# Transformer block: RWKV branch, top-k sparse attention, gated merge, feed-forward

A Trainium2 kernel in Tile, and a series of changes to it. Each change is traced through the code, then its result is given.

The kernel handles 1024 tokens in two halves of 512. Every fp32 operand of an `mm3` product is split into a rounded high part and a remainder, and `mm3` sums three matmul products per output in one PSUM bank. `psA` gives three PSUM banks to `acc` and `psM` gives five to `mix`. Long products are Python generators: a foreground phase such as `rwkv` calls `pump(n)`, which advances the generators queued in `fill` by n matmul units, and `run_over` turns a negative yield into such a call. Intermediate results pass through DRAM tiles such as `d_rw`, `d_g` and `d_h`, and tracked dependencies and slot releases order DMA queues, TensorE, ScalarE, VectorE and GpSimd.

## The inputs

The reference program's inputs, by name, type and shape:

~~~text
x: float32 [1, 1024, 1024]
norm1_g: float32 [1024]
w_in: float32 [1024, 5960]
tshift_mu: float32 [1792]
w_decay_up: float32 [64, 512]
w0: float32 [512]
a_up: float32 [64, 512]
a0: float32 [512]
g_up: float32 [128, 512]
k_k: float32 [512]
k_a: float32 [512]
r_k: float32 [8, 64]
lnx_g: float32 [512]
lnx_b: float32 [512]
w_o_rwkv: float32 [512, 1024]
w_o_att: float32 [512, 1024]
w_out: float32 [1024, 1024]
norm2_g: float32 [1024]
w_ffn_in: float32 [1024, 5632]
w_ffn_out: float32 [2816, 1024]
normf_g: float32 [1024]
~~~

## The kernel

This version passes the check below. Parts that the changes do not touch are left out, as marked.

~~~python
import math
from collections import deque
from contextlib import ExitStack, nullcontext
import numpy as np
import concourse.bass as bass
import concourse.tile as tile
from concourse import mybir
from concourse._compat import with_exitstack
F32 = mybir.dt.float32
F32R = mybir.dt.float32r
BF16 = mybir.dt.bfloat16
I32 = mybir.dt.int32
I16 = mybir.dt.int16
U16 = mybir.dt.uint16
I8 = mybir.dt.int8
AF = mybir.ActivationFunctionType
ALU = mybir.AluOpType
AX = mybir.AxisListType
D = 1024
S = 1024
HT = 512
NFF = 22
GROUPS = [(0, 8), (8, 8), (16, 6)]
TOPK = 256
C1 = math.exp(-0.5)
NEG = -3.0e38
BIG = 1.0e30
CT_R, CT_K, CT_V, CT_WA, CT_GD = 0, 4, 8, 12, 13
CT_Q, CT_AK, CT_AV = 14, 18, 22
CT_IQ, CT_IK = 26, 30
CT_GA, CT_GB = 31, 39
NCT = 47
P_N1, P_N2, P_NF, P_MU, P_W0, P_A0, P_KK, P_KA, P_LG, P_LB, P_RK = 0, 8, 16, 24, 38, 42, 46, 50, 54, 58, 62
NPAR = 66
K_ID, K_ONE, K_CAUS = range(3)
@with_exitstack
def block_kernel(ctx: ExitStack, tc: tile.TileContext, ins: dict, outT: bass.AP, stop=None, dbg=None):
    nc = tc.nc
    V, A, G, T, SY = nc.vector, nc.scalar, nc.gpsimd, nc.tensor, nc.sync
    cp = ctx.enter_context(tc.tile_pool(name="cp", bufs=1))
    wp = ctx.enter_context(tc.tile_pool(name="wp", bufs=2))
    tp = ctx.enter_context(tc.tile_pool(name="tp", bufs=4))
    dp = ctx.enter_context(tc.tile_pool(name="dp", bufs=1, space=bass.MemoryType.DRAM))
    psA = ctx.enter_context(tc.tile_pool(name="psA", bufs=3, space=bass.MemoryType.PSUM))
    psM = ctx.enter_context(tc.tile_pool(name="psM", bufs=5, space=bass.MemoryType.PSUM))
    par = cp.tile([128, NPAR], F32, name="par")
    omu = cp.tile([128, 14], F32, name="omu")
    rsk = cp.tile([128, 2, 4], F32, name="rsk")
    kc = cp.tile([128, 2, 128], F32, name="kc")
    state = cp.tile([128, 4, 64], F32, tag="S", name="S", bufs=2)
# ... lines 51 to 54 left out
    hb = cp.tile([128, 16], F32, name="hb")
# ... lines 56 to 58 left out
    mhalf = cp.tile([128, 16], F32, name="mhalf")
    V.memset(mhalf, -0.5)
    widx = cp.tile([128, 8, 8], F32, name="widx")
    halo = cp.tile([128, 14], F32, name="halo")
    smp = ctx.enter_context(tc.tile_pool(name="smp", bufs=1, side="right"))
    smp.tile([128, 48], F32, name="edge")
    def scratch(name, shape):
        return [dp.tile(shape, F32, name=f"{name}{h}") for h in range(2)]
    d_rw = {ct: dp.tile([n, 128, S], F32, name=f"d_rw{ct}")
# ... lines 68 to 77 left out
    d_s = dp.tile([4, 2, HT], F32, name="d_s")
    d_bs = [dp.tile([2, 4, 256], F32, name=f"d_bs{q}") for q in range(4)]
    d_n = [dp.tile([64, 32, 32], F32, name=f"d_n{q}") for q in range(4)]
    d_w = [dp.tile([64, 32, 32], F32, name=f"d_w{q}") for q in range(4)]
    def acc():
        return psA.tile([128, HT], F32, tag="acc", name="acc")
    def mix():
        return psM.tile([128, HT], F32, tag="mix", name="mix")
    def tmp():
        return tp.tile([128, HT], F32, tag="tmp", name="tmp")
    def split(hi, lo, x):
        A.activation(hi, x, AF.Copy)
        V.tensor_tensor(lo, x, hi.bitcast(F32), op=ALU.subtract)
    wq = [SY]
    def raw_weights(src, nk=8):
        st = wp.tile([128, nk, 128], F32, tag="wst", name="wst", bufs=3)
        wq[0].dma_start(st, src)
        return st
    def weights(src, nk=8, rush=True, st=None, pool=None):
        with tc.high_priority() if rush else nullcontext():
            if st is None:
                st = raw_weights(src, nk)
            hi, lo = ((pool or wp).tile([128, nk, 128], F32R, tag=tag, name=tag, bufs=8 if pool else None)
                      for tag in ("whi", "wlo"))
            split(hi, lo, st)
        return hi, lo
    def mm3(ps, w, act, nk=8, wk=0, ak=0, tok=None):
        whi, wlo = w
        ahi, alo = act
        tok = slice(0, HT) if tok is None else tok
        for k in range(nk):
            T.matmul(ps, whi[:, wk + k, :], ahi[:, ak + k, tok], start=k == 0, stop=False)
            T.matmul(ps, whi[:, wk + k, :], alo[:, ak + k, tok], start=False, stop=False)
            if k % 2:
                yield 4
        for k in range(nk):
            T.matmul(ps, wlo[:, wk + k, :], ahi[:, ak + k, tok], start=False, stop=k == nk - 1)
            if k % 4 == 3 or k == nk - 1:
                yield k % 4 + 1
    fill = deque()
    credit = [0]
    def pump(n):
        credit[0] += n
        while credit[0] > 0 and fill:
            try:
                credit[0] -= abs(next(fill[0]))
            except StopIteration:
                fill.popleft()
        if not fill:
            credit[0] = 0
    beside = [None]
    def ticks(n, m):
        for i in range(m):
            pump(n * (i + 1) // m - n * i // m)
            next(beside[0], None)
    def run(*gens):
        for g in gens:
            for _ in g:
                pass
    def run_over(gen):
        for n in gen:
            if n < 0:
                pump(-n)
# ... lines 141 to 157 left out
    def act_tiles(pool, tag, tags=None):
        hi, lo = ((tags or (f"{tag}hi", f"{tag}lo"))[i] for i in range(2))
        return (pool.tile([128, 8, HT], F32R, tag=hi, name=f"{tag}hi"),
                pool.tile([128, 8, HT], F32R, tag=lo, name=f"{tag}lo"))
    def opened(side, name, **kw):
        stack = ExitStack()
        return stack, stack.enter_context(tc.tile_pool(name=name, bufs=1, side=side, reuse_waits="tile", **kw))
    class Rms:
        def __init__(self, h, tok=slice(0, HT)):
            self.h, self.tok, self.n = h, tok, (tok.stop - tok.start) // 128
            self.acc = tp.tile([128, HT], F32, tag="sacc", name="sacc", bufs=2)
        def add(self, k):
            n = 128 * self.n
            if k == 0:
                A.activation(self.acc[:, :n], self.h[:, 0, self.tok], AF.Square)
            else:
                sq = tmp()
                A.activation(sq[:, :n], self.h[:, k, self.tok], AF.Square)
                V.tensor_tensor(self.acc[:, :n], self.acc[:, :n], sq[:, :n], op=ALU.add)
        def columns(self, rs2=None):
            ss, n = mix(), self.n
            for t in range(n):
                T.matmul(ss[:, 2 * t:2 * t + 2], self.acc[:, t * 128:(t + 1) * 128], ones[:, 0:2],
                         start=True, stop=True)
            rs = cp.tile([128, 4], F32, tag="rs", name="rs", bufs=1)
            V.tensor_scalar(rs[:, :n], ss[:, 0:2 * n:2], 1.0 / D, 1e-6, op0=ALU.mult, op1=ALU.add)
            if rs2 is None:
                rs2 = cp.tile([128, 4], F32, tag="rs2", name="rs2", bufs=1)
            G.tensor_tensor(rs2[:, :n], rs[:, :n], mhalf[:, :n], op=ALU.pow)
            self.rs2 = rs2
        def spread(self):
            rb = mix()
            for t in range(self.n):
                T.matmul(rb[:, t * 128:(t + 1) * 128], self.rs2[:, t:t + 1].to_broadcast([128, 128]), ident,
                         start=True, stop=True)
            return rb[:, :128 * self.n]
        def row(self):
            rb = self.spread()
            row = tp.tile([128, HT], F32, tag="sacc", name="row", bufs=2)
            A.activation(row, rb, AF.Copy)
            return row
    def gsplit(hi, lo, x, gcol):
        g = par[:, gcol:gcol + 1]
        A.activation(hi, x, AF.Copy, scale=g)
        V.scalar_tensor_tensor(lo, x, g, hi.bitcast(F32), op0=ALU.mult, op1=ALU.subtract)
    def load_x(half, h, js):
        src = ins["xT"][:, half * HT:(half + 1) * HT].rearrange("(k p) t -> p k t", p=128)
        for j in js:
            SY.dma_start(h[:, j, :], src[:, j, :])
    rows = [None, None]
    def proj(ct, us, out, off=0):
        w = weights(ins["w_in"][ct])
        for half, u in enumerate(us):
            ps = acc()
            o = off if half == 0 else 0
            yield from mm3(ps[:, :HT - o], w, u, tok=slice(o, HT))
            out(half, ps)
    def stage(pool, dt=F32):
        return pool.tile([128, 2, HT], dt, tag="stg", name="stg", bufs=2)
    def shifted(st, half, ct, x):
        mu = par[:, P_MU + ct:P_MU + ct + 1]
        s, y = st[:, half, :], tmp()
        V.tensor_tensor(y, x, rows[half], op=ALU.mult)
        A.activation(s, y, AF.Copy, scale=omu[:, ct:ct + 1])
        V.scalar_tensor_tensor(s[:, 1:], y[:, :HT - 1], mu, s[:, 1:], op0=ALU.mult, op1=ALU.add)
        if half == 0:
            V.tensor_copy(halo[:, ct:ct + 1], y[:, HT - 1:HT])
        else:
            V.scalar_tensor_tensor(s[:, 0:1], halo[:, ct:ct + 1], mu, s[:, 0:1], op0=ALU.mult, op1=ALU.add)
    def proj_rwkv(us, pj, groups):
        for g0, n in groups:
            for j in range(n):
                st = stage(pj)
                yield from proj(g0 + j, us, lambda half, ps: shifted(st, half, g0 + j, ps))
                SY.dma_start(d_rw[g0][j], st.rearrange("p h t -> p (h t)"))
    def rope_a(cs, ps, half, off=0, scale=1.0):
        n, t0 = HT - off, half * HT + off
        ab = tmp(), tmp()
        for i in range(2):
            V.scalar_tensor_tensor(ab[i][:, :n], ps[:, :n], scale, cs[:, i, t0:t0 + n], op0=ALU.mult, op1=ALU.mult)
        return ab
    def rope_b(cs, ps, ab, pj, dst, half, off=0, scale=1.0):
        n, t0 = HT - off, half * HT + off
        for i, op in ((1, ALU.subtract), (0, ALU.add)):
            u, d = tmp(), ab[1 - i]
            V.scalar_tensor_tensor(u[:, :n], ps[:, :n], scale, cs[:, i, t0:t0 + n], op0=ALU.mult, op1=ALU.mult)
            V.tensor_tensor(d[:, :n], d[:, :n], u[:, :n], op=op)
            st = stage(pj, F32R)
            split(st[:, 0, :n], st[:, 1, :n], d[:, :n])
            for rows_, d in dst:
                SY.dma_start(d[:, :, :, off:].rearrange("i h (p s) t -> s (h p) i t", s=2)[1 - i],
                             st[rows_, :, :n].bitcast(F32))
    def proj_rope(ct, us, pj, cs, dst, scale=1.0, off=0):
        wa, wb = weights(ins["w_in"][ct]), weights(ins["w_in"][ct + 1])
        for half, u in enumerate(us):
            o = off if half == 0 else 0
            ps = acc()
            yield from mm3(ps[:, :HT - o], wa, u, tok=slice(o, HT))
            ab = rope_a(cs, ps, half, o, scale)
            ps = acc()
            yield from mm3(ps[:, :HT - o], wb, u, tok=slice(o, HT))
            rope_b(cs, ps, ab, pj, dst(half), half, o, scale)
    def rope_one(cs, x, half):
        c = slice(half * HT, (half + 1) * HT)
        dst, s = tmp(), tmp()
        A.activation(s[0:32, :], x[32:64, :], AF.Copy, scale=-1.0)
        A.activation(s[32:64, :], x[0:32, :], AF.Copy)
        V.tensor_tensor(dst[0:64, :], x[0:64, :], cs[0:64, 0, c], op=ALU.mult)
        V.tensor_tensor(s[0:64, :], s[0:64, :], cs[0:64, 1, c], op=ALU.mult)
        V.tensor_tensor(dst[0:64, :], dst[0:64, :], s[0:64, :], op=ALU.add)
        return dst
    def first(us, xp, pj, cp2, cs):
        hs = [xp[half].tile([128, 8, HT], F32, tag=f"h{half}", name="h") for half in range(2)]
        st0 = raw_weights(ins["w_in"][CT_IK])
        load_x(0, hs[0], range(2))
        st1 = raw_weights(ins["w_in"][CT_WA])
        load_x(0, hs[0], range(2, 8))
        load_x(1, hs[1], range(8))
        SY.dma_start(cs, ins["rope"])
        ws = [weights(None, st=st, rush=False) for st in (st0, st1)]
        sqs, raws = [], []
        for half, h in enumerate(hs):
            for k in range(8):
                gsplit(us[half][0][:, k, :], us[half][1][:, k, :], h[:, k, :], P_N1 + k)
            sqs.append(Rms(h))
            for k in range(8):
                sqs[half].add(k)
            uhi, ulo = us[half]
            pss = [acc(), acc()]
            for k in range(8):
                for (whi, _), ps in zip(ws, pss):
                    T.matmul(ps, whi[:, k, :], uhi[:, k, :], start=k == 0, stop=False)
                    T.matmul(ps, whi[:, k, :], ulo[:, k, :], start=False, stop=False)
            for (_, wlo), ps in zip(ws, pss):
                for k in range(8):
                    T.matmul(ps, wlo[:, k, :], uhi[:, k, :], start=False, stop=k == 7)
            raw = cp2.tile([128, HT], F32, tag=f"raw{half}", name="raw")
            A.activation(raw, pss[0], AF.Copy)
            wa = cp2.tile([128, HT], F32, tag=f"wa{half}", name="wa")
            A.activation(wa, pss[1], AF.Copy)
            raws.append((raw, wa))
        def scale(half):
            rows[half] = sqs[half].row()
            for i in range(2):
                c = cs[:, i, half * HT:(half + 1) * HT]
                V.tensor_tensor(c, c, rows[half], op=ALU.mult)
        def rest():
            st = stage(pj)
            for half in range(2):
                shifted(st, half, CT_WA, raws[half][1])
            SY.dma_start(d_rw[CT_WA][0], st.rearrange("p h t -> p (h t)"))
            for half in range(2):
                ik = rope_one(cs, raws[half][0], half)
                kst = stage(pj, F32R)
                split(kst[0:64, 0, :], kst[0:64, 1, :], ik[0:64, :])
                for i in range(2):
                    SY.dma_start(d_ik[half].rearrange("c (p s) t -> s p c t", s=2)[i],
                                 kst[32 * i:32 * i + 32, :, :].bitcast(F32))
        return sqs, scale, rest, raws
    def proj_iq(us, pj, cs, between, sqs, scale, rest, raws):
        off = 256
        sqs[0].columns(rsk[:, 0, :])
        wa = weights(ins["w_in"][CT_IQ], rush=False)
        psa = [mix(), mix()]
        yield from mm3(psa[0][:, :HT - off], wa, us[0], tok=slice(off, HT))
        sqs[1].columns(rsk[:, 1, :])
        yield from mm3(psa[1], wa, us[1])
        wb = weights(ins["w_in"][CT_IQ + 1])
        for half, o in enumerate((off, 0)):
            ps = acc()
            yield from mm3(ps[:, :HT - o], wb, us[half], tok=slice(o, HT))
            scale(half)
            rope_b(cs, ps, rope_a(cs, psa[half], half, o), pj, [(slice(0, 128), d_iq[half][:, 0:4])], half, o)
        rest()
        yield from between
        yield from proj_rope(CT_IQ + 2, us, pj, cs, lambda half: [(slice(0, 128), d_iq[half][:, 4:8])], off=off)
        for half in range(2):
            pt = mix()
            for t in range(4):
                T.transpose(pt[:, t * 128:(t + 1) * 128], raws[half][0][:, t * 128:(t + 1) * 128], ident)
            for t in range(4):
                V.tensor_scalar(widx[:, 4 * half + t, :], pt[:, t * 128 + 64:t * 128 + 72], rsk[:, half, t:t + 1],
                                64 ** -0.5 * 8 ** -0.5, op0=ALU.mult, op1=ALU.mult)
            yield 4
    def proj_v(us, pj):
        def flip(raw, half, j):
            pt = mix()
            for t in range(4):
                T.transpose(pt[:, t * 128:(t + 1) * 128], raw[:, t * 128:(t + 1) * 128], ident)
            st = stage(pj)
            for t in range(4):
                A.activation(st[:, 0, t * 128:(t + 1) * 128], pt[:, t * 128:(t + 1) * 128], AF.Copy,
                             scale=rsk[:, half, t:t + 1])
            SY.dma_start(d_v[half][:, :, j * 128:(j + 1) * 128].rearrange("t p c -> p t c"),
                         st[:, 0, :].rearrange("p (t c) -> p t c", t=4))
        prev = []
        for j in range(4):
            def out(half, ps):
                if len(prev) > 1:
                    flip(*prev.pop(0))
                raw = tmp()
                A.activation(raw, ps, AF.Copy)
                prev.append((raw, half, j))
            yield from proj(CT_AV + j, us, out)
        for x in prev:
            yield 4
            flip(*x)
        yield 4
    def proj_qk(us, pj, cs):
        for g in range(2):
            yield from proj_rope(CT_AK + 2 * g, us, pj, cs, lambda half: [
                (slice(64 * a, 64 * a + 64), d_k[half][2 * g + a].rearrange("(i e) p t -> i e p t", i=2)) for a in range(2)])
            yield from proj_rope(CT_Q + 2 * g, us, pj, cs, lambda half: [
                (slice(0, 128), d_q[half][:, 4 * g:4 * g + 4])], scale=0.125)
    def proj_gates(half, u, tiles):
        for g in tiles:
            def out(_, ps):
                t = tmp()
                V.tensor_tensor(t, ps, rows[half], op=ALU.mult)
                A.activation(t, t, AF.Tanh, scale=0.5)
                A.dma_start(d_g[half][g], t)
            yield from proj(CT_GA + g, [u], out)
    V.memset(state, 0.0)
    sref = [state]
    def rwkv_consts(p):
        ind = p.tile([128, 128], F32, name="ind")[:, 0:32]
        SY.dma_start(ind, ins["ind"])
        wup = p.tile([128, 512], F32, name="wup")
        SY.dma_start(wup, ins["wa_up"])
        gup = p.tile([128, 512], F32, name="gup")
        SY.dma_start(gup, ins["g_up"])
        rmask = p.tile([128, 256], F32, name="rmask")
        SY.dma_start(rmask, ins["rmask"])
        ind16 = p.tile([16, 512], F32R, name="ind16")
# ... lines 392 to 394 left out
        for tag, n in [("wa", 256), ("gd", 256), ("x0", 1024), ("x7", 1024), ("v", 1024), ("x1", 1024), ("x2", 1024),
                       ("x4", 1024), ("x5", 1024), ("x3", 1024), ("AR", 2048), ("rhs", 512), ("UV0", 1024),
                       ("UV1", 1024), ("BK0", 1024), ("BK1", 1024), ("x6", 1024)]:
            p.tile([128, n], F32, tag=tag, name=tag)
        cmask = p.tile([128, 192], F32, name="cmask")
        SY.dma_start(cmask, ins["cmask"])
        p.tile([128, 64], F32, name="edge")
        return cmask, wup, gup, rmask, ind, ind16
    def rwkv(half, p, consts, ready=None):
        cmask, wup, gup, rmask, ind, ind16 = consts
        def t4(tag, shape=(128, 4, 256)):
            return p.tile(list(shape), F32, tag=tag, name=tag)
        for q in range(2 * half, 2 * half + 2):
            c0 = q % 2 * 256
            def load(tag, ct, n):
                t = p.tile([128, n, 256], F32, tag=tag, name=tag)
                (G if q == 0 else SY).dma_start(t, d_rw[ct][:, :, q * 256:(q + 1) * 256].rearrange("c p t -> p c t"))
                return t
# ... lines 413 to 438 left out
            P = p.tile([128, 4, 4, 65], F32, tag="P", name="P")
# ... lines 440 to 444 left out
            PC = p.tile([128, 4, 4], F32, tag="PC", name="PC")
            V.tensor_copy(PC, P[:, :, :, 64])
            def sums(x):
                ps = mix()
                for ct in range(4):
                    T.matmul(ps[32 * ct:32 * ct + 32, 0:256], ind, x[:, ct, :], start=True, stop=True)
                return ps[:, 0:256]
            km = t4("x5")
            kk = t4("x3")
            AR = p.tile([128, 4, 4, 2, 64], F32, tag="AR", name="AR")
            sq = AR.rearrange("p c n s t -> p (c n s t)")[:, 0:1024].rearrange("p (c t) -> p c t", c=4)
            for ct in range(4):
                V.tensor_scalar(km[:, ct, :], ta[:, ct, :], hb[:, 8 + ct:9 + ct], hb[:, 12 + ct:13 + ct],
                                op0=ALU.mult, op1=ALU.add)
                A.activation(kk[:, ct, :], k[:, ct, :], AF.Copy, scale=par[:, P_KK + ct:P_KK + ct + 1])
            V.tensor_tensor(km, km, k, op=ALU.mult)
            A.activation(sq, kk, AF.Square)
            pump((30, 16, 16, 20)[q])
            ps = sums(sq)
            nq = p.tile([128, 2, 128], F32, tag="rhs", name="nq")
            V.tensor_scalar(nq.rearrange("p a b -> p (a b)"), ps, 1e-24, None, op0=ALU.max)
            pump(4)
            ps = mix()
            for t in range(2):
                T.transpose(ps[:, t * 128:(t + 1) * 128], nq[:, t, :], ident)
            nr = p.tile([128, 16], F32, tag="nr", name="nr")
            V.tensor_copy(nr.rearrange("p (t c e) -> p t c e", t=2, c=4),
                          ps[:, 0:256].rearrange("p (t c k) -> p t c k", t=2, c=4)[:, :, :, 0:2])
            nr2 = p.tile([128, 2, 2, 8], F32, tag="tw", name="nr2")
            nr3 = nr.rearrange("p (t h) -> p t h", t=2)
            G.tensor_tensor(nr3, nr3, mhalf.rearrange("p (t h) -> p t h", t=2), op=ALU.pow)
            split(nr2[:, :, 0, :].bitcast(F32R), nr2[:, :, 1, :].bitcast(F32R), nr3)
            pump((34, 36, 30, 30)[q])
            ps = mix()
            for t in range(2):
                T.transpose(ps[0:16, t * 128:(t + 1) * 128], nr2[:, t].rearrange("p i h -> p (i h)"), ident)
            nrT = p.tile([16, 256], F32R, tag="rhs", name="nrT")
            A.activation(nrT, ps[0:16, 0:256], AF.Copy)
            pump(10)
            for c in range(2):
                ps = mix()
# ... lines 486 to 491 left out
            UV = [p.tile([128, 2, 512], F32, tag=f"UV{i}", name="UV") for i in range(2)]
# ... lines 493 to 505 left out
            BK = [p.tile([128, 2, 2, 4, 64], F32, tag=f"BK{c}", name="BK") for c in range(2)]
            for c in range(2):
                s2 = slice(2 * c, 2 * c + 2)
                V.tensor_tensor(BK[c][:, :, :, 1:3, :].rearrange("p c r s t -> p (c r) (s t)"),
                                ta[:, s2, :].rearrange("p c (r t) -> p (c r) t", r=2),
# ... lines 511 to 515 left out
            for ct in range(4):
                V.scalar_tensor_tensor(rk[:, ct, :], r[:, ct, :], par[:, P_RK + ct:P_RK + ct + 1], km[:, ct, :],
                                       op0=ALU.mult, op1=ALU.mult)
            pump((28, 38, 32, 32)[q])
            bs = p.tile([128, 256], F32, tag="wa", name="bs")
            A.activation(bs, sums(rk), AF.Copy)
            for e in range(2):
                SY.dma_start(d_bs[q][e], bs[e::32, :])
            if q == 2:
                ready()
            MT = []
            for c in range(4):
                pr, pa = divmod(c, 2)
                m = p.tile([128, 8, 128], F32, tag=f"x{c}", name="MT")
                pss = [mix(), mix()]
                for hh in range(4):
                    for g in range(2):
                        h = 2 * hh + g
                        ct, ro = h // 2, slice((h % 2) * 64, (h % 2) * 64 + 64)
                        T.matmul(pss[g][:, hh * 128:(hh + 1) * 128],
                                 BK[ct // 2][ro, ct % 2, pr, 2 * pa:2 * pa + 2, :].rearrange("p s t -> p (s t)"),
                                 AR[ro, ct, c, :, :].rearrange("p s t -> p (s t)"), start=True, stop=True)
# ... lines 538 to 547 left out
            NAT = []
            for pr in range(2):
                n = p.tile([128, 2, 512], F32, tag=f"x{4 + pr}", name="NAT")
# ... lines 551 to 558 left out
            N = p.tile([128, 32, 32], F32, tag="x6", name="N")
            for par_ in range(2):
                SY.dma_start(N[64 * par_:64 * par_ + 64], d_n[q])
            W = p.tile([128, 16, 32], F32, tag="x7", name="W")
# ... lines 563 to 565 left out
            tw = p.tile([128, 160], F32, tag="tw", name="tw")
# ... lines 567 to 574 left out
            TT = p.tile([128, 2, 8, 64], F32, tag="BK0", name="TT")
            TZ = p.tile([128, 2, 2, 8, 32], F32, tag="BK1", name="TZ")
# ... lines 577 to 603 left out
            def inner(pr):
                ps = mix()
                for h, pa, ba, kb in both:
                    hc = hd[h][3]
                    T.matmul(ps[ba:ba + 64, hc], MT[2 * pr + pa][kb:kb + 64, h, ba:ba + 64],
                             UV[pr][kb:kb + 64, pa, hc], start=True, stop=True)
                rhs = p.tile([128, 512], F32, tag="rhs", name="rhs")
                A.activation(rhs, ps, AF.Copy)
                return rhs
# ... lines 613 to 637 left out
            for pr in range(2):
                yb = p.tile([128, 2, 512], F32, tag=("P", "x6")[pr], name="yb")
                yc, y2 = yb[:, 0, :], yb[:, 1, :]
                for pa in range(2):
# ... lines 642 to 670 left out
                    new = cp.tile([128, 4, 64], F32, tag="S", name="S", bufs=2)
# ... lines 672 to 683 left out
                mn = p.tile([128, 8], F32, tag="mn", name="mn", bufs=2)
# ... lines 685 to 690 left out
                vr = p.tile([128, 8], F32, tag="vr", name="vr", bufs=2)
                V.tensor_reduce(vr, y2.rearrange("p (h t) -> p h t", h=8), axis=AX.X, op=ALU.add)
                V.tensor_scalar(vr, vr, 1.0 / 64, 64e-5, op0=ALU.mult, op1=ALU.add)
                rs = p.tile([128, 8], F32, tag="yrs", name="yrs", bufs=2)
# ... lines 695 to 699 left out
            else:
                pump(62)
            finish(*late)
    def pieces(n):
        m = -(-n // 512)
        return [(i * (n // m), n // m) for i in range(m)]
    blocks_of = [range(4 * h, 4 * h + 4) for h in range(2)]
    LATE = [7, 6]
    def masks(bp, p):
        caus = p.tile([128, 128], F32, name="caus")
        G.dma_start(caus, ins["consts"][:, K_CAUS, :])
        bias, kept = {}, {}
        for b in range(8):
            n = (b + 1) * 128
            if b in LATE:
                kept[b] = bp.tile([128, n], F32, name=f"kept{b}")
                bias[b] = kept[b].bitcast(BF16)[:, 0:n]
            else:
                bias[b] = bp.tile([128, n], BF16, name=f"bias{b}")
            if b < 2:
                V.memset(bias[b], 0.0)
                V.tensor_scalar(bias[b][:, b * 128:], caus, BIG / 3.0e38, None, op0=ALU.mult)
        bp.tile([128, 16], F32, name="edge")
        return caus, bias, kept
    def scores(keep, p, caus, kept):
        ik = p.tile([128, 2, S], F32R, name="ik")
        for h in range(2):
            for e in range(2):
                SY.dma_start(ik[64 * e:64 * e + 64, :, h * HT:(h + 1) * HT].bitcast(F32),
                             d_ik[h].rearrange("c p t -> p c t"))
        sc = {}
        for b in range(2, 8):
            n = (b + 1) * 128
            iq = p.tile([128, 8, 128], F32R, tag="iq", name="iq", bufs=2)
            o = (b % 4) * 128
            for i in range(2):
                SY.dma_start(iq[64 * i:64 * i + 64, :, :].bitcast(F32),
                             d_iq[b // 4][i, :, :, o:o + 128].rearrange("h p t -> p h t"))
            s = kept[b] if b in kept else keep.tile([128, n], F32, tag=f"sc{b}", name="sc")
            for c, w in pieces(n):
                for h in range(8):
                    ps = mix()
                    for i in range(2):
                        T.matmul(ps[:, :w], iq[:, h, :], ik[:, i, c:c + w], start=i == 0, stop=i == 1)
                    rl = p.tile([128, 512], F32, tag="rl", name="rl", bufs=3)
                    A.activation(rl[:, :w], ps[:, :w], AF.Relu)
                    if h == 0:
                        V.tensor_scalar(s[:, c:c + w], rl[:, :w], widx[:, b, 0:1], 0.0, op0=ALU.mult, op1=ALU.add)
                    else:
                        V.scalar_tensor_tensor(s[:, c:c + w], rl[:, :w], widx[:, b, h:h + 1], s[:, c:c + w],
                                               op0=ALU.mult, op1=ALU.add)
                    pump(2)
            V.tensor_tensor(s[:, n - 128:n], s[:, n - 128:n], caus, op=ALU.add)
            sc[b] = s
        return sc
    def image(s, t):
        si = s.bitcast(I32)
        V.tensor_scalar(t, si, 31, 0x7fffffff, op0=ALU.arith_shift_right, op1=ALU.bitwise_and)
        V.tensor_tensor(si, si, t, op=ALU.bitwise_xor)
    def select(p, xs, order, nv, bias, junk, junka, scratch):
        nb = len(order)
        def small(tag):
            return p.tile([128, nb], F32, tag=f"{tag}{nb}", name=tag)
# ... lines 763 to 821 left out
    def attend(half, p, bias):
        blocks, nk = blocks_of[half], (half + 1) * HT
        def load(hp, behind=None):
            eng = G
            k = p.tile([128, 2, 2, nk], F32R, tag="k", name="k", bufs=2)
# ... lines 827 to 833 left out
            v = p.tile([128, nk // 128, 128], F32, tag="v", name="v", bufs=2)
# ... lines 835 to 838 left out
        def load_q(hp, part):
            q = p.tile([128, 2, 256], F32R, tag="q", name="q", bufs=2 + 2 * half)
            for i in range(2):
                G.dma_start(q[64 * i:64 * i + 64, :, :].bitcast(F32),
                            d_q[half][i, 2 * hp:2 * hp + 2, :, part * 256:part * 256 + 256].rearrange("g p t -> p g t"))
            kqv[hp][1].append(q)
        def logits(hp, bi, e, kqv, sm):
# ... lines 846 to 848 left out
            L = p.tile([128, nk], F32, tag="L", name="L", bufs=4)
            mx = smp.tile([128, 2], F32, tag="mx", name="mx", bufs=4)
# ... lines 851 to 861 left out
        def turn(bi, L):
            b, pts = blocks[bi], []
            for c in range(0, b + 1, 4):
                w = min(4, b + 1 - c)
                ps = mix()
                for j in range(w):
                    T.transpose(ps[:, j * 128:(j + 1) * 128], L[:, (c + j) * 128:(c + j + 1) * 128], ident)
                pt = p.tile([128, 4, 128], F32, tag="pt", name="pt", bufs=4 + 4 * half)
                A.activation(pt[:, :w, :], ps[:, :w * 128].rearrange("p (j t) -> p j t", j=w), AF.Copy)
                pts.append(pt)
            return pts
        def values(bi, pts, kqv, py):
            b, v = blocks[bi], kqv[2]
            for j in range(b, -1, -1):
                for e in range(2):
                    T.matmul(py[64 * e:64 * e + 64, bi * 128:(bi + 1) * 128], v[:, j, 64 * e:64 * e + 64],
                             pts[e][j // 4][:, j % 4, :], start=j == b, stop=j == 0)
        def close1(sm):
            ri = smp.tile([128, 2, 4], F32, tag="ri", name="ri", bufs=2)
            V.reciprocal(ri.rearrange("p e b -> p b e"), sm)
            return ri
        def close2(ri, py, hp):
# ... lines 884 to 893 left out
            y = p.tile([128, HT], F32, tag="y", name="y")
# ... lines 895 to 899 left out
        def close3(x, hp):
            rb = tmp()
            for e in range(2):
                SY.dma_start(rb[64 * e:64 * e + 64, :], d_s[hp][e].partition_broadcast(64))
            return rb, x[1]
        def close4(x, hp):
            rb, y = x
            V.tensor_tensor(rb, y, rb, op=ALU.mult)
            SY.dma_start(d_yb[half][hp], rb)
        def close(closing):
            step, hp, x = closing.pop()
            if step == 2:
                closing.append((3 if half else 4, hp, close2(x, pys[hp], hp)))
            elif step == 3:
                closing.append((4, hp, close3(x, hp)))
            else:
                close4(x, hp)
# ... lines 917 to 919 left out
        for i in range(len(units) + 2):
            if i < len(units):
# ... lines 922 to 930 left out
                if bi == 0:
                    sms[hp] = smp.tile([128, 4, 2], F32, tag="sm", name="sm", bufs=3)
# ... lines 933 to 940 left out
            if i >= 2:
# ... lines 942 to 948 left out
                if bi2 == 3:
                    closing.append((2, hp2, ri))
                elif closing:
                    close(closing)
# ... lines 953 to 955 left out
    def merge(half, zp, zs):
        yt = yhi, ylo = act_tiles(zp, "y", ("s0", "s1"))
        mt = act_tiles(zp, "m", ("s2", "s3"))
        for j in range(8):
            t = tmp()
            SY.dma_start(t, (d_ya if j < 4 else d_yb)[half][j % 4])
            split(yhi[:, j, :], ylo[:, j, :], t)
        yield -30
        for d in range(8):
            w = weights(ins["w_o"][d])
            ga, gb = tmp(), tmp()
            SY.dma_start(ga, d_g[half][d])
            SY.dma_start(gb, d_g[half][8 + d])
            pa = acc()
            yield from mm3(pa, w, yt, nk=4)
            V.scalar_tensor_tensor(ga, ga, 1.0, pa, op0=ALU.add, op1=ALU.mult)
            pb = acc()
            yield from mm3(pb, w, yt, nk=4, wk=4, ak=4)
            V.scalar_tensor_tensor(gb, gb, 1.0, pb, op0=ALU.add, op1=ALU.mult)
            V.tensor_tensor(ga, ga, gb, op=ALU.add)
            A.activation(mt[0][:, d, :], ga, AF.Copy, scale=0.5)
            V.scalar_tensor_tensor(mt[1][:, d, :], ga, 0.5, mt[0][:, d, :].bitcast(F32), op0=ALU.mult,
                                   op1=ALU.subtract)
        yield -10
        h = zp.tile([128, 8, HT], F32, tag="s0", name="h")
        load_x(half, h, range(8))
        sq = Rms(h)
        zt = zhi, zlo = act_tiles(zp, "z", ("s1", "s3"))
        for d in range(8):
            ps = acc()
            yield from mm3(ps, weights(ins["w_out"][d]), mt)
            V.tensor_tensor(h[:, d, :], h[:, d, :], ps, op=ALU.add)
            A.activation(zhi[:, d, :], h[:, d, :], AF.Copy, scale=par[:, P_N2 + d:P_N2 + d + 1])
            SY.dma_start(d_h[half][d], h[:, d, :])
            sq.add(d)
        for d in range(8):
            V.scalar_tensor_tensor(zlo[:, d, :], h[:, d, :], par[:, P_N2 + d:P_N2 + d + 1],
                                   zhi[:, d, :].bitcast(F32), op0=ALU.mult, op1=ALU.subtract)
        zs.extend((zt, sq))
    def mm3_late(pss, ws, act):
        ahi, alo = act
        for ks in (range(7), range(7, 8)):
            for ps, (whi, wlo) in zip(pss, ws):
                for w in (whi, wlo):
                    for k in ks:
                        T.matmul(ps, w[:, k, :], ahi[:, k, :], start=k == 0 and w is whi, stop=False)
                    yield len(ks)
        for ps, (whi, _) in zip(pss, ws):
            for k in range(8):
                T.matmul(ps, whi[:, k, :], alo[:, k, :], start=False, stop=k == 7)
            yield 8
    def ffn_in(f, zs, gi):
        z, sq = zs[:2]
        g0, gn = GROUPS[gi]
        for j in range(gn):
# ... lines 1011 to 1024 left out
            row = zs[2]
            x, t = tmp(), tmp()
            V.tensor_tensor(x, pg, row, op=ALU.mult)
            A.activation(t, x, AF.Tanh, scale=0.5)
# ... lines 1029 to 1032 left out
    def ffn_out(half, zp, f, gi, sqs=None):
        gn = GROUPS[gi][1]
        final = sqs is not None
        if final:
            h = zp.tile([128, 8, HT], F32, tag="s1", name="h")
            sqs.append(Rms(h))
            for d in range(8):
                G.dma_start(h[:, d, :], d_h[half][d])
        for d in range(8):
            w = weights(ins["w_fo1"][d] if final else ins["w_fo0"][gi, d], gn)
            if final:
                t = h[:, d, :]
            else:
                t = tmp()
                SY.dma_start(t, d_h[half][d])
            ps = acc()
            yield from mm3(ps, w, f, nk=gn)
            V.tensor_tensor(t, t, ps, op=ALU.add)
            if final:
                sqs[0].add(d)
            else:
                SY.dma_start(d_h[half][d], t)
    def norm_out(half, sq):
        yield -18
        sq.columns()
        yield -22
        rb = sq.spread()
        for k in range(8):
            u = sq.h[:, k, sq.tok]
            V.scalar_tensor_tensor(u, u, par[:, P_NF + k:P_NF + k + 1], rb, op0=ALU.mult, op1=ALU.mult)
            SY.dma_start(outT[k * 128:(k + 1) * 128, half * HT + sq.tok.start:half * HT + sq.tok.stop], u)
    def finish_out(half, zp, f):
        gn = GROUPS[-1][1]
        h = zp.tile([128, 8, HT], F32, tag="s1", name="h")
        for d in range(8):
            G.dma_start(h[:, d, :], d_h[half][d])
        with tc.tile_pool(name="wf", bufs=8, side="left", reuse_waits="tile") as wf:
            ws, before = [], None
            for o in range(0, HT, 256):
                tok = slice(o, o + 256)
                sq = Rms(h, tok)
                for d in range(8):
                    if o == 0:
                        ws.append(weights(ins["w_fo1"][d], gn, pool=wf))
                    ps = acc()
                    run(mm3(ps[:, :256], ws[d], f, nk=gn, tok=tok))
                    V.tensor_tensor(h[:, d, tok], h[:, d, tok], ps[:, :256], op=ALU.add)
                    sq.add(d)
                    if before is not None and d in (1, 3):
                        next(before, None)
                        if d == 3:
                            run(before)
                before = norm_out(half, sq)
                next(before)
            run(before)
    def ffn(half, zp, zs, kept):
        for gi in range(len(GROUPS)):
            f = act_tiles(zp, "f", ("s2", "s0"))
            yield from ffn_in(f, zs, gi)
            if gi < len(GROUPS) - 1:
                yield from ffn_out(half, zp, f, gi)
        kept.append(f)
    def chain(*gens):
        for g in gens:
            yield from g
# ... lines 1098 to 1106 left out
    cs = cp2.tile([128, 2, S], F32, name="cs")
# ... lines 1108 to 1118 left out
    junkl = bp.tile([128, S], I8, name="junkl")
    with tc.tile_pool(name="se2", bufs=1, side="right", reuse_waits="tile") as sp2:
        order = [5, 2, 4, 3]
        for b in order + LATE:
            image(scs[b], sp2.tile([128, (b + 1) * 128], I32, tag="im", name="im", bufs=2))
            pump(10)
        junk = [sp2.tile([128, S], BF16, tag=f"junk{i}", name="junk") for i in range(2)]
        for y in select(sp2, [scs[b] for b in order], order, 2, bias, *junk,
                        lambda n: sp2.tile([128, S], BF16, tag="mk", name="mk", bufs=4)[:, :n]):
# ... lines 1128 to 1140 left out
    def att0():
        spj.close()
        su.pop().close()
        at0.append(opened("right", "at0"))
        gates = proj_gates(1, us[1], range(16))
        for _ in range(16):
            yield next(gates)
        yield from blend(attend(0, at0[0][1], bias), gates, 2, 2)
# ... lines 1149 to 1151 left out
    def ready():
        run(*fill)
        fill.clear()
        at0[0][0].close()
        su.pop().close()
        zps.append(opened("left", "zp0"))
        m = merge(0, zps[0][1], z0)
        next(m)
        fill.append(chain(m, ffn(0, zps[0][1], z0, f0)))
# ... lines 1161 to 1164 left out
    with tc.tile_pool(name="at1", bufs=1, side="right", reuse_waits="tile") as ap:
# ... lines 1166 to 1182 left out
def _consts():
    i = np.arange(128)
    p, f = i[:, None], i[None, :]
    k = np.zeros((128, 3, 128), np.float32)
    k[:, K_ID] = p == f
    k[:, K_ONE] = 1.0
    k[:, K_CAUS] = np.where(f <= p, 0.0, NEG)
    return k
def _rope():
    inv = (np.float32(1.0) / np.power(np.float32(10000.0), np.arange(32, dtype=np.float32) * np.float32(2.0)
                                      / np.float32(64.0))).astype(np.float32)
    ang = (np.arange(S, dtype=np.float32)[:, None] * inv[None, :]).astype(np.float32).astype(np.float64)
    r = np.zeros((128, 2, S), np.float32)
    r[:, 0] = np.tile(np.cos(ang).T, (4, 1))
    r[:, 1] = np.tile(np.sin(ang).T, (4, 1))
    return r
def _layout(x, norm1_g, w_in, tshift_mu, w_decay_up, w0, a_up, a0, g_up, k_k, k_a, r_k,
            lnx_g, lnx_b, w_o_rwkv, w_o_att, w_out, norm2_g, w_ffn_in, w_ffn_out, normf_g):
    def cols(w):
        k, c = w.shape
        return np.ascontiguousarray(w.reshape(k // 128, 128, c // 128, 128).transpose(2, 1, 0, 3))
    def vec(v):
        return v.reshape(-1, 128).T
# ... lines 1206 to 1208 left out
    def halves(w):
        return w.reshape(D, 2, 4, 2, 32).transpose(0, 1, 3, 2, 4).reshape(D, 512)
# ... lines 1211 to 1224 left out
    a["rmask"] = np.tile((np.arange(256) % 64 != 0).astype(np.float32), (128, 1))
# ... lines 1226 to 1235 left out
def kernel(**inputs):
# ... lines 1237 to 1240 left out
    ins = {k: nc.dram_tensor(f"in_{k}", v.shape, mybir.dt.from_np(v.dtype), kind="ExternalInput").ap()
           for k, v in arrays.items()}
    out = nc.dram_tensor("out_T", (D, S), F32, kind="ExternalOutput").ap()
# ... lines 1244 to 1249 left out
~~~

## The check

Each version is built for the chip and then run in the instruction-level simulator with its race detector on. The run must end, and the outputs must be finite and agree with the reference within bounds. A version can fail by a data race (a PSUM bank conflict among them), a semaphore race, a deadlock, NaN or inf, wrong values, a read of memory that it has not written, or a refusal by the build. The simulator fills memory that was never written with NaN and refuses most reads of bytes that still belong to an earlier tile. Tile gives a tile its slot at its first write; tiles of one tag take their slots in the order in which the code first writes them, while other ready work may be reordered; a deadlock over slots is found when the kernel is built.

## Change 1, to the kernel above

~~~diff
--- before.py
+++ after.py
@@ -114,6 +114,15 @@
             T.matmul(ps, wlo[:, wk + k, :], ahi[:, ak + k, tok], start=False, stop=k == nk - 1)
             if k % 4 == 3 or k == nk - 1:
                 yield k % 4 + 1
+    def mm3_last(pss, ws, act, nk, tok=slice(0, HT)):
+        ahi, alo = act
+        for ks in (range(nk - 1), range(nk - 1, nk)):
+            for ps, (whi, wlo) in zip(pss, ws):
+                for w, a in ((whi, ahi), (wlo, ahi), (whi, alo)):
+                    for k in ks:
+                        T.matmul(ps, w[:, k, :], a[:, k, tok], start=k == 0 and w is whi and a is ahi,
+                                 stop=k == nk - 1 and a is alo)
+                    yield len(ks)
     fill = deque()
     credit = [0]
     def pump(n):
@@ -268,17 +277,25 @@
         return dst
     def first(us, xp, pj, cp2, cs):
         hs = [xp[half].tile([128, 8, HT], F32, tag=f"h{half}", name="h") for half in range(2)]
+        lead = 3
         st0 = raw_weights(ins["w_in"][CT_IK])
-        load_x(0, hs[0], range(2))
+        load_x(0, hs[0], range(lead))
         st1 = raw_weights(ins["w_in"][CT_WA])
-        load_x(0, hs[0], range(2, 8))
+        load_x(0, hs[0], range(lead, 8))
         load_x(1, hs[1], range(8))
         SY.dma_start(cs, ins["rope"])
-        ws = [weights(None, st=st, rush=False) for st in (st0, st1)]
+        ws = [tuple(wp.tile([128, 8, 128], F32R, tag=tag, name=tag) for tag in ("whi", "wlo")) for _ in range(2)]
         sqs, raws = [], []
         for half, h in enumerate(hs):
+            if half == 0:
+                A.activation(ws[0][0], st0, AF.Copy)
             for k in range(8):
+                if half == 0 and k == lead:
+                    A.activation(ws[1][0], st1, AF.Copy)
                 gsplit(us[half][0][:, k, :], us[half][1][:, k, :], h[:, k, :], P_N1 + k)
+            if half == 0:
+                for (whi, wlo), st in zip(ws, (st0, st1)):
+                    tc.keep_in_program_order(V.tensor_tensor(wlo, st, whi.bitcast(F32), op=ALU.subtract))
             sqs.append(Rms(h))
             for k in range(8):
                 sqs[half].add(k)
~~~

The change makes `first` allocate its weight tiles itself, rounding `st0` and `st1` into the two `whi` tiles around the first `gsplit` calls and forming both `wlo` tiles afterwards in kept program order, and it defines `mm3_last`. Two things are to be checked: whether `st0` and `st1` stay intact until both `wlo` subtractions have read them, and whether every `whi` and `wlo` is complete before its matmuls read it.

`raw_weights` draws `st0` and `st1` from tag `wst`, `bufs=3`, so both have slots and the first load of `proj_iq` takes the third. Each is read twice: by its `A.activation` into `whi`, and by `V.tensor_tensor(wlo, st, whi.bitcast(F32), op=ALU.subtract)`. A slot is released after all accessors of its tile, so a fourth `wst` load waits for the subtraction on `st0`. The subtractions stand behind eight `gsplit` calls, which wait for `h`, the parameters and the roundings issued ahead of them. None of that needs a free `wst` or a third `whi`, so no circle forms.

`whi` and `wlo` have two slots each in `wp`, and `ws` takes exactly two. One activation writes a whole `whi`, one subtraction a whole `wlo`, and every `T.matmul` on them is issued afterwards, so the read-after-write dependency puts it behind the write. Half 1 rewrites neither. The `CT_IQ` weights get a slot once half 1 has read `ws[0]`. `mm3_last` is only defined here.

Verdict: it passes the check.

Result: the version passed the check.

## Change 2, on top of change 1

~~~diff
--- before.py
+++ after.py
@@ -301,10 +301,11 @@
                 sqs[half].add(k)
             uhi, ulo = us[half]
             pss = [acc(), acc()]
-            for k in range(8):
-                for (whi, _), ps in zip(ws, pss):
-                    T.matmul(ps, whi[:, k, :], uhi[:, k, :], start=k == 0, stop=False)
-                    T.matmul(ps, whi[:, k, :], ulo[:, k, :], start=False, stop=False)
+            for i in range(8 + lead):
+                for (whi, _), ps, k in zip(ws, pss, (i, i - lead)):
+                    if 0 <= k < 8:
+                        T.matmul(ps, whi[:, k, :], uhi[:, k, :], start=k == 0, stop=False)
+                        T.matmul(ps, whi[:, k, :], ulo[:, k, :], start=False, stop=False)
             for (_, wlo), ps in zip(ws, pss):
                 for k in range(8):
                     T.matmul(ps, wlo[:, k, :], uhi[:, k, :], start=False, stop=k == 7)
@@ -318,11 +319,12 @@
             for i in range(2):
                 c = cs[:, i, half * HT:(half + 1) * HT]
                 V.tensor_tensor(c, c, rows[half], op=ALU.mult)
-        def rest():
+        def shift():
             st = stage(pj)
             for half in range(2):
                 shifted(st, half, CT_WA, raws[half][1])
             SY.dma_start(d_rw[CT_WA][0], st.rearrange("p h t -> p (h t)"))
+        def rest():
             for half in range(2):
                 ik = rope_one(cs, raws[half][0], half)
                 kst = stage(pj, F32R)
@@ -330,8 +332,8 @@
                 for i in range(2):
                     SY.dma_start(d_ik[half].rearrange("c (p s) t -> s p c t", s=2)[i],
                                  kst[32 * i:32 * i + 32, :, :].bitcast(F32))
-        return sqs, scale, rest, raws
-    def proj_iq(us, pj, cs, between, sqs, scale, rest, raws):
+        return sqs, scale, rest, shift, raws
+    def proj_iq(us, pj, cs, between, sqs, scale, rest, shift, raws):
         off = 256
         sqs[0].columns(rsk[:, 0, :])
         wa = weights(ins["w_in"][CT_IQ], rush=False)
@@ -356,6 +358,7 @@
                 V.tensor_scalar(widx[:, 4 * half + t, :], pt[:, t * 128 + 64:t * 128 + 72], rsk[:, half, t:t + 1],
                                 64 ** -0.5 * 8 ** -0.5, op0=ALU.mult, op1=ALU.mult)
             yield 4
+        shift()
     def proj_v(us, pj):
         def flip(raw, half, j):
             pt = mix()
@@ -480,7 +483,7 @@
             ps = sums(sq)
             nq = p.tile([128, 2, 128], F32, tag="rhs", name="nq")
             V.tensor_scalar(nq.rearrange("p a b -> p (a b)"), ps, 1e-24, None, op0=ALU.max)
-            pump(4)
+            pump(14)
             ps = mix()
             for t in range(2):
                 T.transpose(ps[:, t * 128:(t + 1) * 128], nq[:, t, :], ident)
@@ -491,7 +494,7 @@
             nr3 = nr.rearrange("p (t h) -> p t h", t=2)
             G.tensor_tensor(nr3, nr3, mhalf.rearrange("p (t h) -> p t h", t=2), op=ALU.pow)
             split(nr2[:, :, 0, :].bitcast(F32R), nr2[:, :, 1, :].bitcast(F32R), nr3)
-            pump((34, 36, 30, 30)[q])
+            pump((24, 26, 22, 26)[q])
             ps = mix()
             for t in range(2):
                 T.transpose(ps[0:16, t * 128:(t + 1) * 128], nr2[:, t].rearrange("p i h -> p (i h)"), ident)
@@ -533,7 +536,7 @@
             for ct in range(4):
                 V.scalar_tensor_tensor(rk[:, ct, :], r[:, ct, :], par[:, P_RK + ct:P_RK + ct + 1], km[:, ct, :],
                                        op0=ALU.mult, op1=ALU.mult)
-            pump((28, 38, 32, 32)[q])
+            pump((28, 38, 26, 32)[q])
             bs = p.tile([128, 256], F32, tag="wa", name="bs")
             A.activation(bs, sums(rk), AF.Copy)
             for e in range(2):
@@ -724,7 +727,6 @@
     LATE = [7, 6]
     def masks(bp, p):
         caus = p.tile([128, 128], F32, name="caus")
-        G.dma_start(caus, ins["consts"][:, K_CAUS, :])
         bias, kept = {}, {}
         for b in range(8):
             n = (b + 1) * 128
@@ -735,10 +737,10 @@
                 bias[b] = bp.tile([128, n], BF16, name=f"bias{b}")
             if b < 2:
                 V.memset(bias[b], 0.0)
-                V.tensor_scalar(bias[b][:, b * 128:], caus, BIG / 3.0e38, None, op0=ALU.mult)
         bp.tile([128, 16], F32, name="edge")
         return caus, bias, kept
     def scores(keep, p, caus, kept):
+        SY.dma_start(caus, ins["consts"][:, K_CAUS, :])
         ik = p.tile([128, 2, S], F32R, name="ik")
         for h in range(2):
             for e in range(2):
@@ -768,6 +770,8 @@
                     pump(2)
             V.tensor_tensor(s[:, n - 128:n], s[:, n - 128:n], caus, op=ALU.add)
             sc[b] = s
+        for b in range(2):
+            V.tensor_scalar(bias[b][:, b * 128:], caus, BIG / 3.0e38, None, op0=ALU.mult)
         return sc
     def image(s, t):
         si = s.bitcast(I32)
@@ -974,7 +978,7 @@
         yt = yhi, ylo = act_tiles(zp, "y", ("s0", "s1"))
         mt = act_tiles(zp, "m", ("s2", "s3"))
         for j in range(8):
-            t = tmp()
+            t = ylo[:, j, :].bitcast(F32)
             SY.dma_start(t, (d_ya if j < 4 else d_yb)[half][j % 4])
             split(yhi[:, j, :], ylo[:, j, :], t)
         yield -30
@@ -998,9 +1002,16 @@
         load_x(half, h, range(8))
         sq = Rms(h)
         zt = zhi, zlo = act_tiles(zp, "z", ("s1", "s3"))
+        pss = []
+        if half == 0:
+            pss = [acc(), acc()]
+            yield from mm3_last(pss, [weights(ins["w_out"][d]) for d in range(2)], mt, 8)
         for d in range(8):
-            ps = acc()
-            yield from mm3(ps, weights(ins["w_out"][d]), mt)
+            if d < len(pss):
+                ps = pss[d]
+            else:
+                ps = acc()
+                yield from mm3(ps, weights(ins["w_out"][d]), mt)
             V.tensor_tensor(h[:, d, :], h[:, d, :], ps, op=ALU.add)
             A.activation(zhi[:, d, :], h[:, d, :], AF.Copy, scale=par[:, P_N2 + d:P_N2 + d + 1])
             SY.dma_start(d_h[half][d], h[:, d, :])
~~~

The change skews the matmuls of `first`, defers `shift`, retunes `pump`, moves the `caus` load and mask fill into `scores`, loads `merge` inputs into `ylo`, and pairs two `w_out` products when `half == 0`. Two things are to be checked: whether `split` reads each raw value in `ylo` before overwriting it, and whether `caus` and `bias[0]`, `bias[1]` are written before every reader.

In `merge` the DMA fills `t = ylo[:, j, :].bitcast(F32)`. `split` issues `A.activation(hi, x, AF.Copy)`, which reads that slice into `yhi`, then `V.tensor_tensor(lo, x, hi.bitcast(F32), op=ALU.subtract)`, which reads the slice and overwrites it. The subtraction needs `hi`, so it starts after the activation has read the raw value. Its own read and write meet element for element. The Trainium skill's VectorE page gives `tensor_tensor` no 2-port mode, so no second port writes ahead. The eight slices are disjoint.

`masks` now allocates `caus` without loading it and only clears `bias[0]` and `bias[1]`. `scores` opens with `SY.dma_start(caus, ins["consts"][:, K_CAUS, :])`, issued before the adds of `caus` for blocks 2 to 7 and before the two fills. The fills write columns 0:128 of `bias[0]` and 128:256 of `bias[1]`, after the memsets. The `select` loop works on finished scores, and `att0` hands `bias` to `attend` further down. Every reader is therefore issued behind its writer and tracked.

Verdict: it passes the check.

Result: the version passed the check.

## Change 3, on top of change 2

~~~diff
--- before.py
+++ after.py
@@ -536,7 +536,7 @@
             for ct in range(4):
                 V.scalar_tensor_tensor(rk[:, ct, :], r[:, ct, :], par[:, P_RK + ct:P_RK + ct + 1], km[:, ct, :],
                                        op0=ALU.mult, op1=ALU.mult)
-            pump((28, 38, 26, 32)[q])
+            pump((28, 38, 32, 32)[q])
             bs = p.tile([128, 256], F32, tag="wa", name="bs")
             A.activation(bs, sums(rk), AF.Copy)
             for e in range(2):
@@ -1002,12 +1002,10 @@
         load_x(half, h, range(8))
         sq = Rms(h)
         zt = zhi, zlo = act_tiles(zp, "z", ("s1", "s3"))
-        pss = []
-        if half == 0:
-            pss = [acc(), acc()]
-            yield from mm3_last(pss, [weights(ins["w_out"][d]) for d in range(2)], mt, 8)
+        pss = [acc(), acc()]
+        yield from mm3_last(pss, [weights(ins["w_out"][d]) for d in range(2)], mt, 8)
         for d in range(8):
-            if d < len(pss):
+            if d < 2:
                 ps = pss[d]
             else:
                 ps = acc()
@@ -1066,15 +1064,23 @@
             sqs.append(Rms(h))
             for d in range(8):
                 G.dma_start(h[:, d, :], d_h[half][d])
+        def w(d):
+            return weights(ins["w_fo1"][d] if final else ins["w_fo0"][gi, d], gn)
+        pss = []
+        if not final:
+            pss = [acc(), acc()]
+            yield from mm3_last(pss, [w(d) for d in range(2)], f, gn)
         for d in range(8):
-            w = weights(ins["w_fo1"][d] if final else ins["w_fo0"][gi, d], gn)
             if final:
                 t = h[:, d, :]
             else:
                 t = tmp()
                 SY.dma_start(t, d_h[half][d])
-            ps = acc()
-            yield from mm3(ps, w, f, nk=gn)
+            if d < len(pss):
+                ps = pss[d]
+            else:
+                ps = acc()
+                yield from mm3(ps, w(d), f, nk=gn)
             V.tensor_tensor(t, t, ps, op=ALU.add)
             if final:
                 sqs[0].add(d)
@@ -1099,12 +1105,19 @@
             for o in range(0, HT, 256):
                 tok = slice(o, o + 256)
                 sq = Rms(h, tok)
+                if o == 0:
+                    ws = [weights(ins["w_fo1"][d], gn, pool=wf) for d in range(3)]
+                    pss = [acc()[:, :256] for _ in range(3)]
+                    run(mm3_last(pss, ws, f, gn, tok))
                 for d in range(8):
-                    if o == 0:
-                        ws.append(weights(ins["w_fo1"][d], gn, pool=wf))
-                    ps = acc()
-                    run(mm3(ps[:, :256], ws[d], f, nk=gn, tok=tok))
-                    V.tensor_tensor(h[:, d, tok], h[:, d, tok], ps[:, :256], op=ALU.add)
+                    if o == 0 and d < 3:
+                        ps = pss[d]
+                    else:
+                        if o == 0:
+                            ws.append(weights(ins["w_fo1"][d], gn, pool=wf))
+                        ps = acc()[:, :256]
+                        run(mm3(ps, ws[d], f, nk=gn, tok=tok))
+                    V.tensor_tensor(h[:, d, tok], h[:, d, tok], ps, op=ALU.add)
                     sq.add(d)
                     if before is not None and d in (1, 3):
                         next(before, None)
~~~

The change uses `mm3_last` for the first two outputs of `merge` in both halves and of non-final `ffn_out`, and for three in `finish_out`, and raises one `pump` count. Two things are to be checked: whether the two `whi`/`wlo` slots serve `merge(1)`'s pair beside weights held by a paused `fill` generator, and whether the three `acc` slots in `finish_out` are released before a fourth is needed.

`wp` has two slots each for `whi` and `wlo`. `run_over` turns `yield -30` and `yield -10` of `merge(1)` into `pump(30)` and `pump(10)`. A final `ffn_out` in `fill` uses `mm3` with 6 chunks, yielding 4, 4, 4, 4, 2: 18 units an output. From its head, 30 units cover output 0 and 12 units of output 1; 10 more finish output 1 and issue k = 0, 1 of output 2. It stops holding one `whi`, one `wlo` and one `acc`.

`merge(1)` then enters `mm3_last`. Its first weight takes the second `whi`; `A.activation(hi, x, AF.Copy)` for its second needs a third. The paused output's matmuls come with `run(*fill)` after `merge(1)`, and k = 7 of the first weight comes after k = 0..6 of the second. `tc.manual_schedule(engines={mybir.EngineType.PE})` keeps the matmuls in program order, so both releases stand behind matmuls lacking that `whi`. The unrounded tile and two later loads fill `wst`.

In `finish_out` the add for `d == 0` frees an `acc` before the fourth; the build already fails above.

Verdict: it deadlocks.

Result: the version deadlocked.

~~~text
DeadlockException: Deadlock detected!
Tile whi_12437 (needed by I-12439, InstActivation from kernel.py::89) is waiting for a slot of tag 'whi' (without tag= or offset=, a tile's tag is its name) of pool 'wp' (bufs=2); all of that tag's slots are held by whi_12407, whi_12431.
Tile wst_12574 (needed by I-12575, InstDMACopy from kernel.py::94) is waiting for a slot of tag 'wst' (without tag= or offset=, a tile's tag is its name) of pool 'wp' (bufs=3); all of that tag's slots are held by wst_12435, wst_12500, wst_12537.
If the tiles on a line above must be live at the same time, raise bufs= for their tag or give some of them another tag.
  line 1285, in kernel: with tile.TileContext(nc) as tc:
~~~

## Change 4, on top of change 2

~~~diff
--- before.py
+++ after.py
@@ -978,7 +978,7 @@
         yt = yhi, ylo = act_tiles(zp, "y", ("s0", "s1"))
         mt = act_tiles(zp, "m", ("s2", "s3"))
         for j in range(8):
-            t = ylo[:, j, :].bitcast(F32)
+            t = tmp()
             SY.dma_start(t, (d_ya if j < 4 else d_yb)[half][j % 4])
             split(yhi[:, j, :], ylo[:, j, :], t)
         yield -30
@@ -1002,16 +1002,9 @@
         load_x(half, h, range(8))
         sq = Rms(h)
         zt = zhi, zlo = act_tiles(zp, "z", ("s1", "s3"))
-        pss = []
-        if half == 0:
-            pss = [acc(), acc()]
-            yield from mm3_last(pss, [weights(ins["w_out"][d]) for d in range(2)], mt, 8)
         for d in range(8):
-            if d < len(pss):
-                ps = pss[d]
-            else:
-                ps = acc()
-                yield from mm3(ps, weights(ins["w_out"][d]), mt)
+            ps = acc()
+            yield from mm3(ps, weights(ins["w_out"][d]), mt)
             V.tensor_tensor(h[:, d, :], h[:, d, :], ps, op=ALU.add)
             A.activation(zhi[:, d, :], h[:, d, :], AF.Copy, scale=par[:, P_N2 + d:P_N2 + d + 1])
             SY.dma_start(d_h[half][d], h[:, d, :])
@@ -1066,15 +1059,23 @@
             sqs.append(Rms(h))
             for d in range(8):
                 G.dma_start(h[:, d, :], d_h[half][d])
+        def w(d):
+            return weights(ins["w_fo1"][d] if final else ins["w_fo0"][gi, d], gn)
+        pss = []
+        if not final:
+            pss = [acc(), acc()]
+            yield from mm3_last(pss, [w(d) for d in range(2)], f, gn)
         for d in range(8):
-            w = weights(ins["w_fo1"][d] if final else ins["w_fo0"][gi, d], gn)
             if final:
                 t = h[:, d, :]
             else:
                 t = tmp()
                 SY.dma_start(t, d_h[half][d])
-            ps = acc()
-            yield from mm3(ps, w, f, nk=gn)
+            if d < len(pss):
+                ps = pss[d]
+            else:
+                ps = acc()
+                yield from mm3(ps, w(d), f, nk=gn)
             V.tensor_tensor(t, t, ps, op=ALU.add)
             if final:
                 sqs[0].add(d)
@@ -1099,12 +1100,19 @@
             for o in range(0, HT, 256):
                 tok = slice(o, o + 256)
                 sq = Rms(h, tok)
+                if o == 0:
+                    ws = [weights(ins["w_fo1"][d], gn, pool=wf) for d in range(3)]
+                    pss = [acc()[:, :256] for _ in range(3)]
+                    run(mm3_last(pss, ws, f, gn, tok))
                 for d in range(8):
-                    if o == 0:
-                        ws.append(weights(ins["w_fo1"][d], gn, pool=wf))
-                    ps = acc()
-                    run(mm3(ps[:, :256], ws[d], f, nk=gn, tok=tok))
-                    V.tensor_tensor(h[:, d, tok], h[:, d, tok], ps[:, :256], op=ALU.add)
+                    if o == 0 and d < 3:
+                        ps = pss[d]
+                    else:
+                        if o == 0:
+                            ws.append(weights(ins["w_fo1"][d], gn, pool=wf))
+                        ps = acc()[:, :256]
+                        run(mm3(ps, ws[d], f, nk=gn, tok=tok))
+                    V.tensor_tensor(h[:, d, tok], h[:, d, tok], ps, op=ALU.add)
                     sq.add(d)
                     if before is not None and d in (1, 3):
                         next(before, None)
~~~

The change returns `merge` to `tmp` loads and one `mm3` per `w_out` output, and starts non-final `ffn_out` with two outputs and `finish_out` with three through `mm3_last`. Two things are to be checked: whether the four `tmp` slots serve `merge`'s loads beside the other `tmp` users, and whether `acc` and `whi`/`wlo` slots suffice for every group that `mm3_last` holds open at once.

Each of the eight loads in `merge` takes one `tmp`: the DMA writes it, the activation and the subtraction of `split` read it, and it is free. No matmul and no yield lies between, so the loop can pass through a single free slot. Across a yield `merge` holds `ga` and `gb`, and a non-final `ffn_out` holds one `t`. `chain(m, ffn(0, zps[0][1], z0, f0))` runs them one after the other, so these hold at most two of four slots. A final `ffn_out` adds into `h` and uses `tmp` only for squares, which ScalarE and VectorE free.

`merge` opens one `acc` per product and uses one weight pair at a time. A non-final `ffn_out` opens two of three `acc` and both `whi`/`wlo` pairs; paused in `fill`, it stands beside `rwkv`, which writes `mix()`. Its third weights are requested after the pair's last matmul. A final `ffn_out` keeps `mm3`, so it and `merge(1)` need two pairs together. `finish_out` opens three `acc` with weights from `wf`, `bufs=8`, and the add for `d == 0` frees one before `d == 3`.

Verdict: it passes the check.

Result: the version passed the check.

## Change 5, on top of change 2

~~~diff
--- before.py
+++ after.py
@@ -358,7 +358,6 @@
                 V.tensor_scalar(widx[:, 4 * half + t, :], pt[:, t * 128 + 64:t * 128 + 72], rsk[:, half, t:t + 1],
                                 64 ** -0.5 * 8 ** -0.5, op0=ALU.mult, op1=ALU.mult)
             yield 4
-        shift()
     def proj_v(us, pj):
         def flip(raw, half, j):
             pt = mix()
@@ -483,7 +482,7 @@
             ps = sums(sq)
             nq = p.tile([128, 2, 128], F32, tag="rhs", name="nq")
             V.tensor_scalar(nq.rearrange("p a b -> p (a b)"), ps, 1e-24, None, op0=ALU.max)
-            pump(14)
+            pump(4)
             ps = mix()
             for t in range(2):
                 T.transpose(ps[:, t * 128:(t + 1) * 128], nq[:, t, :], ident)
@@ -1066,15 +1065,23 @@
             sqs.append(Rms(h))
             for d in range(8):
                 G.dma_start(h[:, d, :], d_h[half][d])
+        def w(d):
+            return weights(ins["w_fo1"][d] if final else ins["w_fo0"][gi, d], gn)
+        pss = []
+        if not final:
+            pss = [acc(), acc()]
+            yield from mm3_last(pss, [w(d) for d in range(2)], f, gn)
         for d in range(8):
-            w = weights(ins["w_fo1"][d] if final else ins["w_fo0"][gi, d], gn)
             if final:
                 t = h[:, d, :]
             else:
                 t = tmp()
                 SY.dma_start(t, d_h[half][d])
-            ps = acc()
-            yield from mm3(ps, w, f, nk=gn)
+            if d < len(pss):
+                ps = pss[d]
+            else:
+                ps = acc()
+                yield from mm3(ps, w(d), f, nk=gn)
             V.tensor_tensor(t, t, ps, op=ALU.add)
             if final:
                 sqs[0].add(d)
@@ -1099,12 +1106,19 @@
             for o in range(0, HT, 256):
                 tok = slice(o, o + 256)
                 sq = Rms(h, tok)
+                if o == 0:
+                    ws = [weights(ins["w_fo1"][d], gn, pool=wf) for d in range(3)]
+                    pss = [acc()[:, :256] for _ in range(3)]
+                    run(mm3_last(pss, ws, f, gn, tok))
                 for d in range(8):
-                    if o == 0:
-                        ws.append(weights(ins["w_fo1"][d], gn, pool=wf))
-                    ps = acc()
-                    run(mm3(ps[:, :256], ws[d], f, nk=gn, tok=tok))
-                    V.tensor_tensor(h[:, d, tok], h[:, d, tok], ps[:, :256], op=ALU.add)
+                    if o == 0 and d < 3:
+                        ps = pss[d]
+                    else:
+                        if o == 0:
+                            ws.append(weights(ins["w_fo1"][d], gn, pool=wf))
+                        ps = acc()[:, :256]
+                        run(mm3(ps, ws[d], f, nk=gn, tok=tok))
+                    V.tensor_tensor(h[:, d, tok], h[:, d, tok], ps, op=ALU.add)
                     sq.add(d)
                     if before is not None and d in (1, 3):
                         next(before, None)
~~~

The change removes the `shift()` call at the end of `proj_iq`, lowers one `pump` count, and uses `mm3_last` for the first outputs of non-final `ffn_out` and of `finish_out`. Two things are to be checked: whether `acc` slots suffice for the groups that `mm3_last` keeps open together, and whether `d_rw[CT_WA]` is written before `rwkv` loads it.

Each `acc()` is a 512-column fp32 tile, one PSUM bank, and `psA` has three. A non-final `ffn_out` opens two groups in `mm3_last`; the adds for d = 0 and d = 1 read them before a fourth bank is needed at d = 3. `finish_out` opens three, all their matmuls are issued before its `d` loop, and the add for `d == 0` releases `pss[0]` ahead of the fourth `acc`. The slots suffice.

`first` keeps the `CT_WA` product in `raws[half][1]`. The shift and the store `SY.dma_start(d_rw[CT_WA][0], st.rearrange("p h t -> p (h t)"))` live inside `shift`, and `rest` does not contain them. `first` returns `shift` without calling it; `proj_iq` takes it as a parameter, and the call at its end, `shift()`, is deleted. The body never runs, so that store is never issued. `load` in `rwkv` then copies `d_rw[ct][:, :, q * 256:(q + 1) * 256]` for `CT_WA` from DRAM nobody filled. No wait can order a read behind a missing write: the whole slice is NaN.

Verdict: it produces NaN or inf.

Result: the version produced NaN or inf.

~~~text
NonfiniteError: d_rw12_95 has 32768 nan elements, 100%
~~~
